# A change to a kernel

A Trainium2 kernel in raw Bass. Each change is traced through the code before it is run; then its result is given, and at the end why.

## The inputs

From the reference program:

~~~python
D_MODEL = 1024
BATCH = 1
SEQ = 256
DEPTH = 1
CTX_LEN = 256
GRID_W = 64
A_HEADS = 4
A_DK = 128
A_DV = 128
A_KW = A_HEADS * A_DK
A_VW = A_HEADS * A_DV
A_CHUNK = 64
B_GROUPS = 4
B_GW = 128
B_W = B_GROUPS * B_GW
B_CHUNK = 2 * GRID_W
D_FF = -(-8 * D_MODEL // (3 * 256)) * 256
N_MOD = 6
EPS = 1e-6
CTX_STATE_COLS = 2 * A_KW + A_VW
SPLIT_IDX = (A_KW, 2 * A_KW, 2 * A_KW + A_VW, 3 * A_KW + A_VW, 3 * A_KW + 2 * A_VW,
             3 * A_KW + 2 * A_VW + B_W, 3 * A_KW + 2 * A_VW + 2 * B_W,
             3 * A_KW + 2 * A_VW + 2 * B_W + D_MODEL)
IN_COLS = 3 * A_KW + 2 * A_VW + 2 * B_W + 2 * D_MODEL
DEPTH_2 = 2
GLA_HEADS = 4
GLA_DK = 128
GLA_DV = 256
GLA_GATE_RANK = 16
GLA_GATE_TAU = 16.0
GLA_CHUNK = 64
GLA_PROJ = GLA_HEADS * (2 * GLA_DK + 2 * GLA_DV) + GLA_GATE_RANK
SWA_HEADS = 16
SWA_KV_HEADS = 4
SWA_GROUP = SWA_HEADS // SWA_KV_HEADS
SWA_HEAD_DIM = 64
SWA_WINDOW = 128
SWA_BLOCK = 128
ROT_DIM = SWA_HEAD_DIM // 4
ROPE_THETA = 500000.0
def setup_inputs(seed=0):
    out = dict(first_inputs(seed))
    for name, value in second_inputs(seed + 1).items():
        if name != "x":
            out[name + "_2"] = value
    return out
def setup_inputs(seed=0):
    import zlib
    import numpy as np
    out = dict(_drawn_inputs(seed))
    spreads = {}
    factors = {'ctx': 6.684,
     'c_ctx': 8.0,
     'b_mod': 3.808,
     'g_norm_a': 3.344,
     'ln_v_g': 5.54,
     'ln_v_b': 8.0,
     'b_s': 3.652,
     'norm_g_2': 3.778,
     'gla_b_g2_2': 4.394,
     'gla_norm_g_2': 7.933,
     'kv_mod_b_2': 6.692,
     'kv_norm_g_2': 8.0,
     'swa_sinks_2': 64.0,
     'final_norm_g_2': 8.841}
    for name, (base, spread) in spreads.items():
        noise = np.random.default_rng([zlib.crc32(name.encode()), seed]).standard_normal(out[name].shape)
        drawn = base * np.exp(spread * noise) if base else spread * noise
        out[name] = __import__('jax').numpy.asarray(drawn.astype(out[name].dtype))
    for name, factor in factors.items():
        out[name] = (out[name] * factor).astype(out[name].dtype)
    return out
~~~

## The kernel

This version passes the check below. Parts that the changes do not touch are left out, as marked.

~~~python
from contextlib import ExitStack
import numpy as np
from concourse import bass, mybir
D, T, P, KT = 1024, 256, 128, 8
FF = 2816
FT = FF // P
HEADS, CHUNK, NCH = 4, 64, 4
RING = 4
SLOT = 2048
EXPERTS, PH, TOPK = 16384, 8, 16
EPS = 1e-6
PAIRS = EXPERTS // (2 * P)
# ... lines 13 to 28 left out
class Counts:
    def __init__(self, sems):
        self.sems = sems
# ... lines 32 to 34 left out
        return n if self.i is None or name not in self.rates else n + self.i * self.rates[name]
    def skip(self, name, n):
        self.seen[name] = self.seen.get(name, 0) + n
# ... lines 38 to 68 left out
def build(nc, a, out):
    f32, u32, i32 = mybir.dt.float32, mybir.dt.uint32, mybir.dt.int32
    ALU, ACT, AX = mybir.AluOpType, mybir.ActivationFunctionType, mybir.AxisListType
    MUL, ADD, SUB = ALU.mult, ALU.add, ALU.subtract
    ctx = ExitStack()
    with ctx:
# ... lines 75 to 79 left out
        H = sb("H", [P, KT, 2 * T])
        ring_at = nc.sbuf_base
        ring = sb("ring", [P, RING, SLOT])
        xT = sb("xT", [P, KT, T])
        f32r = mybir.dt.float32r
        h_split = nc.alloc_sbuf_tensor_at("h_split", [P, 2, KT, T], f32r, offset=h_at)
# ... lines 86 to 93 left out
        modc = sb("modc", [P, 64])
        kvm = sb("kvm", [P, 16])
        cact = sb("cact", [P, 24])
        gain = sb("gain", [P, 2, 8])
# ... lines 98 to 100 left out
        macc = sb("macc", [P, 3, T])
        arena_at = nc.sbuf_base
# ... lines 103 to 107 left out
        def slot(n):
            return ring[:, n % RING, :]
# ... lines 110 to 116 left out
        def kt(ap, k=KT):
            return ap.rearrange("p (k t) -> p k t", k=k)
        hT = H[:, :, :].rearrange("p k t -> p (k t)")[:, 0:KT * T].rearrange("p (k t) -> p k t", k=KT)
        hT2 = H[:, :, :].rearrange("p k t -> p (k t)")[:, KT * T:2 * KT * T].rearrange("p (k t) -> p k t", k=KT)
        Hc, Hx = H[:, :, 0:T], H[:, :, T:2 * T]
        ident, ones, iota = C("ident"), C("ones"), C("iota")
        BK = [ctx.enter_context(nc.psum_tensor(f"bank{i}", [P, 512], f32)) for i in range(8)]
        NAMES = (["consts_in", "x_in", "ctx_in", "mix_in", "sub_in", "wgl_in", "pos_in", "wg2_in", "cact", "act_step", "dve_step",
                  "mod_acc", "mod_v", "mod_turn", "mod_bank", "proj", "turn", "bank4", "bank5", "sq", "ms", "var", "std", "h",
                  "q_hi", "q_lo", "hi", "split", "lb", "gate", "gates_f", "logf", "expo", "exps", "lin_in",
                  "scores", "masked", "dstate", "state", "o_sum", "o_bank0", "o_bank1", "osq", "oms", "ovar", "ostd",
                  "o_done", "wctx", "s0", "s0_in", "vln", "sgu", "merged", "rows", "y_out", "out_done", "trig",
# ... lines 129 to 135 stand in the diff
        M1 = cut([("fg0", 2048), ("fg1", 2048), ("cum0", 2048), ("cum1", 2048),
                  ("qi0", 1024), ("qi1", 1024), ("ki0", 1024), ("ki1", 1024), ("qd0", 1024), ("qd1", 1024),
                  ("kd0", 1024), ("kd1", 1024), ("tA", 1024), ("tB", 1024), ("q", 1024), ("og", 1024), ("u", 1024),
                  ("vN", 2048), ("vS", 1024), ("sc", 1024), ("kN", 512), ("St", 1536), ("S0", 1024),
                  ("oT", 1024), ("dec", 32), ("stat", 32)] + MIX_SIZES)
        mix_in = arena[:, 31808 - 2048:31808 - 2048 + 2560]
# ... lines 142 to 147 stand in the diff
        wd_split = nc.alloc_sbuf_tensor_at("wd_split", [P, 2, 2, SLOT], f32r, offset=arena_at + 4 * (after_m2 + 2 * FT * T))
        M3 = cut([("cum0", 1024), ("qi0", 1024), ("ki0", 1024), ("kd0", 1024), ("tA", 1024), ("q", 1024), ("k", 1024),
# ... lines 150 to 155 stand in the diff
                    ("cand2", 512), ("cv", 128), ("ci", 128), ("ca", 128), ("cb", 128), ("caf", 128), ("cbf", 128),
                    ("sel", 768), ("eq", 2048), ("hP", 2048)]
        M5_AT = 32768 - sum(n for _, n in M5_SIZES)
        M5 = cut([("gated", M5_AT)] + M5_SIZES)
        G = arena[:, :].rearrange("p (i t) -> p i t", i=P)
# ... lines 161 to 168 left out
        hP = M5["hP"].rearrange("p (k t) -> p k t", k=KT)
# ... lines 170 to 187 left out
        SECTIONS = ([(a["w_mod"], 1, "mod_v" if n in OWN else "mod_acc", 1) for n in range(8)]
# ... lines 189 to 199 left out
                    + [(a["gla_qk"], 1, "proj", 2), (a["kv_mod"], 1, "mod_acc", 1)] * 4
                    + [(a["gla_v"], 1, "proj", 2), (a["kv_mod"], 1, "mod_acc", 1)] * 4
                    + [(a["gla_og"], 4, "proj", 2), (a["gla_out"], 4, "proj", 2)]
                    + peer_sections(0)
# ... lines 204 to 216 stand in the diff
                QUERY.append(range(n, n + panels))
            n += panels if signal is not None else 0
        LOADS_BEFORE, PROJ_BEFORE, loads, n = [], [], [0, 0], 0
        projs = 0
        for _, panels, signal, per in SECTIONS:
# ... lines 222 to 252 left out
        def _(sync):
# ... lines 254 to 257 left out
            sync.dma_start(xT[:, :, :], a["xT"]).then_inc(sems["x_in"], 16)
# ... lines 259 to 326 left out
        def _(pe):
            e = Counts(sems)
            mm = pe.matmul
            panel = [0]
            def next_panel():
                n = panel[0]
                pe.wait_ge(sems[f"loaded{n % RING}"], e.more(f"loaded{n % RING}", 16))
                panel[0] += 1
                return slot(n)
            def ring_bank():
                b = 4 + e.tile % 2
                if e.refill(f"bank{b}"):
                    pe.wait_ge(sems[f"bank{b}"], e.freed(f"bank{b}"))
                e.tile += 1
                return BK[b]
# ... lines 342 to 348 left out
                    pe.wait_ge(sems["mod_row"], len(done))
# ... lines 350 to 371 left out
                        pe.wait_ge(sems["mod_row"], q - 2)
# ... lines 373 to 375 left out
                own_turned(1).then_inc(sems["mod_cols"], 1)
# ... lines 377 to 382 left out
            def mod_between(n):
                while between["turned"] < between["summed"]:
                    m = between["turned"]
                    pe.wait_ge(sems["mod_acc"], e.more("mod_acc"))
                    for j in range(2):
                        c = (between["first"] + m) * 2 + j
                        last = mm(BK[6][:, c:c + 1], macc[:, m % 2, j * P:(j + 1) * P], ones[:, 0:1], start=True, stop=True)
                    last.then_inc(sems["mod_turn"], 1)
                    between["turned"] += 1
                between["summed"] += n
                for _ in range(n):
                    e.skip(f"loaded{panel[0] % RING}", 16)
                    panel[0] += 1
# ... lines 396 to 403 left out
            def fresh(k, blocks=1, name="h"):
                pe.wait_ge(sems[name], e.more(name, blocks))
            def proj_cols(panels, rhs, width, ks=KT, tiles=2, cols=P, first=False, name="h"):
                for n in range(panels):
                    w = next_panel().rearrange("p (k c) -> p k c", k=ks)
                    for j in range(tiles):
                        bank = ring_bank()
                        for k in range(ks):
                            if first and n == 0 and j == 0:
                                fresh(k, int(first), name)
                            last = mm(bank[:, 0:width], w[:, k, j * P:(j + 1) * P], rhs(k), start=(k == 0), stop=(k == ks - 1))
                        last.then_inc(sems["proj"], 1)
            def proj_rows(panels, lhs, tts):
                for _ in range(panels):
                    w = next_panel().rearrange("p (k c) -> p k c", k=KT)
                    for tt in range(tts):
                        bank = ring_bank()
                        for k in range(KT):
                            last = mm(bank[:, 0:2 * P], lhs(k, tt), w[:, k, :], start=(k == 0), stop=(k == KT - 1))
                        last.then_inc(sems["proj"], 1)
# ... lines 424 to 535 left out
                    last.then_inc(sems["proj"], 1)
# ... lines 537 to 557 left out
                            last.then_inc(sems["proj"], 1)
# ... lines 559 to 647 left out
            def x_tiles(n):
                for _ in range(n):
# ... lines 650 to 654 left out
                    for k in range(KT):
                        half = slice(m % 2 * P, m % 2 * P + P)
# ... lines 657 to 660 left out
                    last.then_inc(sems["proj"], 1)
# ... lines 662 to 675 left out
                    last.then_inc(sems["s0"], 1)
# ... lines 677 to 715 left out
            pe.wait_ge(sems["o_done"], e.more("o_done"))
            oT = kt(M1["oT"], 4)
# ... lines 718 to 732 left out
            def up(p):
                w = wd_split[:, p % 2, :, :].rearrange("p s (k c) -> p s k c", k=KT)
                banks = []
                def part(j, a_, b_, first, last_one):
# ... lines 737 to 744 left out
                        last.then_inc(sems["proj"], 1)
                pe.wait_ge(sems["up_hi"], 2 * p + 2)
                if p == 0:
                    pe.wait_ge(sems["up_lo"], 1)
# ... lines 749 to 758 left out
                            pe.wait_ge(sems["up_lo"], p + 1)
# ... lines 760 to 766 left out
            def down(n, j, d, a_, b_):
# ... lines 768 to 773 left out
                pe.wait_ge(sems["hf_lo"], n + 1)
                for j in range(2):
                    pe.wait_ge(sems["wd_hi"], 2 * n + j + 1)
                    for a_, b_ in ((0, 0), (0, 1), (1, 0)):
                        if a_ == 1:
                            pe.wait_ge(sems["wd_lo"], 2 * n + j + 1)
# ... lines 780 to 785 left out
            pe.wait_ge(sems["hf_lo"], FT // 2)
            pe.wait_ge(sems["wd_hi"], FT)
            pe.wait_ge(sems["wd_lo"], FT)
            for d in range(KT):
# ... lines 790 to 792 left out
                if d % 2:
                    last.then_inc(sems["down"] if d < 7 else sems["rows"], 1)
            for k in range(KT):
# ... lines 796 to 798 left out
                    pe.wait_ge(sems["var"], e.freed("var"))
                mm(BK[7][:, 0:T], ones, hT[:, k, :], start=(k == 0), stop=(k == KT - 1), skip_group_check=True)
# ... lines 801 to 810 stand in the diff
            for h in range(HEADS):
# ... lines 812 to 834 stand in the diff
            pe.wait_ge(sems["lin_in"], e.more("lin_in"))
# ... lines 836 to 848 left out
                lin_out(M3, h, 1, 2, v3, None)
# ... lines 850 to 857 stand in the diff
            kq_panel = [None]
            def kq_tile(m, h):
                if m % 2 == 0:
                    kq_panel[0] = next_panel().rearrange("p (k c) -> p k c", k=KT)
# ... lines 862 to 866 left out
                last.then_inc(sems["proj"], 1)
            def rot(n, back):
                pe.wait_ge(*e.tile_out(back))
                src = kS[:, n, :] if n < 4 else qS[:, n - 4, :]
# ... lines 871 to 881 left out
                last.then_inc(sems["proj"], 1)
# ... lines 883 to 894 left out
                    pe.wait_ge(sems["att_sfree"], e.more("att_sfree"))
# ... lines 896 to 942 left out
        def _(act):
            e = Counts(sems)
            A = act.activation
            def evac(name, dst, func, width=T, split=None, **kw):
# ... lines 947 to 949 left out
                src = BK[b][:, 0:width]
# ... lines 951 to 962 stand in the diff
            def norm(src, dst, shift, name=None):
                squares(src, dst, name)
                std_root()
                if shift is not None:
                    for k in range(KT):
                        act.wait_ge(sems["hs"], e.more("hs"))
                        A(dst[:, k, :], dst[:, k, :], ACT.Identity, bias=modc[:, shift + k:shift + k + 1]).then_inc(sems["h"], 1)
# ... lines 970 to 978 left out
            def lin_copy(m, h, E):
                oT, osq = kt(m["oT"], 4 * E), kt(m["osq"] if E == 2 else m["tA"], 4 * E)
                act.wait_ge(sems["o_sum"], e.more("o_sum"))
                src = BK[2 + h % 2][:, 0:E * T].rearrange("p (x t) -> p x t", x=E)
                A(oT[:, h * E:(h + 1) * E, :], src, ACT.Copy)
                A(osq[:, h * E:(h + 1) * E, :], src, ACT.Square).then_inc(sems[f"o_bank{h % 2}"], 1)
            def lin_root(root_buf):
                act.wait_ge(sems["ovar"], e.more("ovar"))
                A(root_buf, root_buf, ACT.Sqrt).then_inc(sems["ostd"], 1)
            def peer(l, scale_col, shift):
                def hi_q(h):
                    m = QUERY[l][h]
                    act.wait_ge(sems[f"loaded{m % RING}"], 16 * (m // RING + 1 + (PAIRS * l if m % RING < 2 else 0)))
# ... lines 992 to 1002 stand in the diff
                    A(h_split[:, 0, k, :], hP[:, k, :], ACT.Identity, bias=modc[:, shift + k:shift + k + 1]).then_inc(sems["h"], 1)
# ... lines 1004 to 1006 left out
                def hi(b):
                    r, j = b // 2 % 2, b % 2
                    if j == 0:
                        act.wait_ge(sems[f"loaded{r}"], e.more(f"loaded{r}", 16))
                    return r, j
                def hi_u(b):
                    r, j = hi(b)
                    A(t_split[:, 1 - j, 0, :].rearrange("p (k c) -> p k c", k=KT),
                      ring[:, r, :].rearrange("p (k j c) -> p j k c", k=KT, j=2)[:, j], ACT.Copy).then_inc(sems["hi"], 1)
# ... lines 1016 to 1060 left out
                        act.wait_ge(sems["proj"], done + b - 1)
# ... lines 1062 to 1116 left out
                    act.wait_ge(sems["hs"], e.more("hs"))
# ... lines 1118 to 1125 left out
                act.wait_ge(sems["cums"], e.more("cums"))
# ... lines 1127 to 1129 left out
                last.then_inc(sems["wexp"], 1)
# ... lines 1131 to 1194 left out
            act.wait_ge(sems["vvar"], e.more("vvar"))
# ... lines 1196 to 1199 left out
            e.tiles("proj", 16)
            def hi_up(p):
                m = UP[p]
                act.wait_ge(sems[f"loaded{m % RING}"], 16 * (m // RING + 1))
                for j in range(2):
                    half = slice(j * D, (j + 1) * D)
                    A(wd_split[:, p % 2, 0, half], slot(m)[:, half], ACT.Copy).then_inc(sems["up_hi"], 1)
# ... lines 1207 to 1212 left out
                act.wait_ge(sems["hs"], e.more("hs"))
# ... lines 1214 to 1216 left out
            def hf_hi(n):
                A(hf_split[:, 0, 2 * n:2 * n + 2, :], hf[:, 2 * n:2 * n + 2, :], ACT.Copy).then_inc(sems["hf_hi"], 1)
            def hi_down(n):
                m = DOWN[n]
                act.wait_ge(sems[f"loaded{m % RING}"], 16 * (m // RING + 1))
                for j in range(2):
                    half = slice(j * D, (j + 1) * D)
                    A(wd_split[:, n % 2, 0, half], slot(m)[:, half], ACT.Copy).then_inc(sems["wd_hi"], 1)
# ... lines 1225 to 1234 left out
                e.tiles("proj", 2)
                act.wait_ge(sems["proj"], e.seen["proj"])
# ... lines 1237 to 1243 left out
            hf_hi(FT // 2 - 1)
            for n in range(2, FT // 2):
# ... lines 1246 to 1251 stand in the diff
                A(hT2[:, k, :], xT[:, k, :], ACT.Square, scale=V("g_final")[:, k:k + 1]).then_inc(sems["sq"], 1)
# ... lines 1253 to 1261 stand in the diff
            A(M3["glT"][0:16, :], BK[evac_gl][0:16, 0:T], ACT.Copy).then_inc(sems[f"bank{evac_gl}"], 1)
            zA, zB = kt(M3["zA"], 4), kt(M3["zB"], 4)
# ... lines 1264 to 1267 left out
            A(M3["zB"], M3["zA"], ACT.Abs).then_inc(sems["act_step"], 1)
            act.wait_ge(sems["act_step"], e.stepped())
            A(M3["zB"], M3["zB"], ACT.Exp, scale=-1.0).then_inc(sems["act_step"], 1)
            act.wait_ge(sems["act_step"], e.stepped())
# ... lines 1272 to 1277 stand in the diff
            A(M3["ki0"], M3["cum0"], ACT.Exp, scale=-tau)
            A(M3["kd0"], M3["tA"], ACT.Exp, scale=tau)
            A(M3["dec"][:, 0:16].rearrange("p (h c) -> p h c", h=4), chunks(M3["cum0"])[:, :, :, CHUNK - 1], ACT.Exp,
# ... lines 1281 to 1294 stand in the diff
            for h in range(HEADS):
                if h + 1 < HEADS:
                    lin_turned(M3, h + 1, 1)
                    if h < 2:
                        og_tiles(1)
                lin_copy(M3, h, 2)
# ... lines 1301 to 1306 stand in the diff
            def shifts(dst, cols):
                for k in range(KT):
                    act.wait_ge(sems["hs"], e.more("hs"))
                    A(dst[:, k, :], dst[:, k, :], ACT.Identity, bias=cols[:, k:k + 1]).then_inc(sems["h"], 1)
            shifts(hT, kvm)
            for g in range(4):
                evac("proj", kt(M4["kS"], 4)[:, g, :], ACT.Copy)
                if g == 0:
                    act.wait_ge(sems["trig"], e.more("trig"))
                    A(M4["sinT"], M4["ang"][:, 0:T], ACT.Sin)
                    A(M4["cosT"], M4["ang"][:, T:2 * T], ACT.Sin, scale=-1.0, bias=C("half_pi")).then_inc(sems["rope_in"], 1)
# ... lines 1318 to 1364 left out
        def _(dve):
            e = Counts(sems)
            TT, TS, STT = dve.tensor_tensor, dve.tensor_scalar, dve.scalar_tensor_tensor
# ... lines 1368 to 1372 left out
            panel = [0]
# ... lines 1374 to 1379 left out
                    dve.tensor_copy(mod_rows[0:2, n * 2 * P:(n + 1) * 2 * P], BK[q % 4][0:2, 0:2 * P]).then_inc(sems["mod_row"], 1)
# ... lines 1381 to 1407 left out
                dve.wait_ge(sems["mod_cols"], 1)
# ... lines 1409 to 1413 left out
            def mod_between(n, c_col):
                for _ in range(n):
                    r, m = panel[0] % RING, mods[0]
                    panel[0] += 1
                    dve.wait_ge(sems[f"loaded{r}"], e.more(f"loaded{r}", 16))
                    w = ring[:, r, :].rearrange("p (k c) -> p k c", k=KT)
                    if m > 1:
                        dve.wait_ge(sems["mod_turn"], m - 1)
                    mods[0] += 1
                    acc = macc[:, m % 2, :]
                    TS(acc, w[:, 0, :], cact[:, c_col:c_col + 1], None, MUL).then_inc(sems["dve_step"], 1)
                    dve.wait_ge(sems["dve_step"], e.stepped())
                    for k in range(1, KT):
                        ins = STT(acc, w[:, k, :], cact[:, c_col + k:c_col + k + 1], acc, MUL, ADD)
                        if k < KT - 1:
                            ins.then_inc(sems["dve_step"], 1)
                            dve.wait_ge(sems["dve_step"], e.stepped())
                    ins.then_inc(sems["mod_acc"], 1)
# ... lines 1432 to 1445 left out
            def norm(src, dst, g, shift):
# ... lines 1447 to 1451 left out
                for k in range(KT):
                    ins = STT(dst[:, k, :], src[:, k, :], g[:, k:k + 1], nrm[:, 0, :], MUL, MUL)
                    if shift:
                        ins.then_inc(sems["hs"], 1)
                if not shift:
                    ins.then_inc(sems["h"], KT)
            def residual(name, gate, mods_behind=(), also={}):
                for k in range(KT):
                    bank, free = ring_tile(name)
                    STT(xT[:, k, :], bank[:, 0:T], modc[:, gate + k:gate + k + 1], xT[:, k, :], MUL, ADD).then_inc(free, 1)
                    if k in mods_behind:
                        used(1)
                        mod_between(1, 16)
                    if k in also:
# ... lines 1466 to 1472 stand in the diff
                    dve.wait_ge(sems["scores"], e.more("scores"))
                    if h >= 2:
                        dve.wait_ge(sems["o_sum"], lins[0] + h - 1)
                    for d in range(dirs):
                        for hf in range(2):
                            rows, cols = slice(64 * hf, 64 * hf + 64), slice(64 * hf, 64 * hf + 64)
                            src = BK[h % 2][:, :].rearrange("p (q n) -> p q n", q=4)
                            ins = dve.copy_predicated(sc[rows, h % 2, 2 * d:2 * d + 2, cols],
                                                      masks[rows, d, :, :], src[rows, 2 * d:2 * d + 2, cols])
                    ins.then_inc(sems["masked"], 1)
                    for d in range(dirs):
                        dve.wait_ge(sems["dstate"], e.more("dstate"))
                        for r in range(3):
                            c = r if d == 0 else NCH - 1 - r
                            dec = m["dec"][:, d * 16 + h * 4 + c:d * 16 + h * 4 + c + 1]
                            b, col = BK[6 + c % 2], c // 2 * E * P
                            before = s0(d, h) if r == 0 else state(m, h, d, r - 1, dirs, E)
                            if before is None:
                                ins = dve.tensor_copy(state(m, h, d, r, dirs, E), b[:, col:col + E * P])
                            else:
                                ins = STT(state(m, h, d, r, dirs, E), before, dec, b[:, col:col + E * P], MUL, ADD)
                            if r < 2:
# ... lines 1495 to 1500 stand in the diff
                dve.wait_ge(sems["oms"], e.more("oms"))
                for pair in range(2):
                    ins = TS(root_buf[:, pair * 512:(pair + 1) * 512], BK[pair][:, :], 1.0 / dv, EPS, MUL, ADD)
                ins.then_inc(sems["ovar"], 1)
                dve.wait_ge(sems["ostd"], e.more("ostd"))
                dve.reciprocal(root_buf, root_buf).then_inc(sems["dve_step"], 1)
                dve.wait_ge(sems["dve_step"], e.stepped())
            def normed(root_buf, dv):
                oT = kt(M1["oT"], 4)
                roots(root_buf, dv)
                for h in range(HEADS):
                    ins = STT(oT[:, h, :], oT[:, h, :], V("g_norm_a")[:, 0:1], root_buf[:, h * T:(h + 1) * T], MUL, MUL)
# ... lines 1513 to 1518 stand in the diff
                    dve.wait_ge(*og_out[b])
                    STT(oT[:, b, :], oT[:, b, :], V("gla_norm_g")[:, b % 2:b % 2 + 1], og[:, b, :], MUL, MUL).then_inc(sems["dve_step"], 1)
# ... lines 1521 to 1525 left out
                roots(root_buf, dv)
                for b in range(8):
# ... lines 1528 to 1533 stand in the diff
                norm(xT, hP, gain[:, 0, :], True)
                for k in range(KT):
                    dve.wait_ge(sems["h"], H_PEER[l] * KT + k + 1)
                    STT(h_split[:, 1, k, :], hP[:, k, :], modc[:, 24 + k:25 + k], h_split[:, 0, k, :].bitcast(f32), ADD, SUB
                        ).then_inc(sems["h_lo"], 1)
# ... lines 1539 to 1574 left out
                def rank(tt, name, k):
# ... lines 1576 to 1604 left out
                    elif name == "where":
                        half, part = k // 3, k % 3
# ... lines 1607 to 1635 left out
                def gate(g, blocks):
                    dve.wait_ge(sems["g_store"], GROUPS * l + g + 1)
                    part = G[:, 0:blocks, 4 * g:4 * g + 4]
                    TT(part, part, BK[6 + g % 2][:, :].rearrange("p (t i) -> p i t", t=4)[:, 0:blocks, :], MUL
                       ).then_inc(sems["g_gate"], 1)
                def mix(b):
# ... lines 1642 to 1645 left out
                    part = arena[:, b * T:b * T + n]
# ... lines 1647 to 1659 left out
                e.tiles("proj", 16)
# ... lines 1661 to 1666 left out
                        e.tiles("proj", 1)
# ... lines 1668 to 1745 left out
                STT(Hc[:, k, :], ctxT[:, k, :], gain[:, 1, k:k + 1], macc[:, 0, :], MUL, MUL).then_inc(sems["hs"], 1)
                ins = STT(Hx[:, k, :], xT[:, k, :], gain[:, 0, k:k + 1], nrm[:, 0, :], MUL, MUL)
                ins.then_inc(sems["hs"], 1)
            dve.wait_ge(sems["hs"], 2 * KT)
# ... lines 1750 to 1762 left out
                ins.then_inc(sems["cums"], 1)
                TS(fg[d], fg[d], -1.0, 1.0, MUL, ADD).then_inc(sems["dve_step"], 1)
                dve.wait_ge(sems["cums"], d + 1)
# ... lines 1766 to 1777 left out
            e.tiles("proj", 4)
# ... lines 1779 to 1786 left out
            e.tiles("proj", 4)
# ... lines 1788 to 1794 left out
                dve.wait_ge(sems["wexp"], e.more("wexp"))
# ... lines 1796 to 1809 left out
                dve.wait_ge(sems["s0"], e.more("s0"))
                dve.tensor_copy(S0[:, d, :, :], BK[3 + 4 * (1 - d)][:, :].rearrange("p (h n) -> p h n", h=4)).then_inc(sems["s0_in"], 1)
            e.tiles("proj", 8)
            for _ in range(4):
                e.tiles("turn", 1)
                e.tiles("proj", 1)
# ... lines 1816 to 1831 left out
                e.tiles("proj", 1)
            e.tiles("proj", 4 + 4)
            e.tiles("turn", 6)
            v_out = e.tile_out()
            e.tiles("proj", 4 + 8)
# ... lines 1837 to 1846 left out
            TS(stat[:, 12:14], stat[:, 7:10:2], EPS, None, ADD).then_inc(sems["vvar"], 1)
            dve.wait_ge(sems["vstd"], e.more("vstd"))
# ... lines 1849 to 1869 left out
            e.tiles("proj", 4)
# ... lines 1871 to 1876 left out
                bank, free = ring_tile("proj")
# ... lines 1878 to 1882 left out
                bank, free = ring_tile("proj")
# ... lines 1884 to 1891 left out
            def lo_up(p):
                for j in range(2):
                    half = slice(j * D, (j + 1) * D)
                    dve.wait_ge(sems["up_hi"], 2 * p + j + 1)
                    ins = TT(wd_split[:, p % 2, 1, half], slot(UP[p])[:, half], wd_split[:, p % 2, 0, half].bitcast(f32), SUB)
                ins.then_inc(sems["up_lo"], 1)
# ... lines 1898 to 1904 left out
                    ).then_inc(sems["h_lo"], 1)
            hf = kt(M2["hf"], FT)
            sil = M2["sil"].rearrange("p (b j t) -> p b j t", b=2, j=2)
            def hf_lo(n):
                dve.wait_ge(sems["hf_hi"], n + 1)
                part = slice(2 * n, 2 * n + 2)
                TT(hf_split[:, 1, part, :], hf[:, part, :], hf_split[:, 0, part, :].bitcast(f32), SUB).then_inc(sems["hf_lo"], 1)
            def lo_down(n):
                for j in range(2):
                    half = slice(j * D, (j + 1) * D)
                    dve.wait_ge(sems["wd_hi"], 2 * n + j + 1)
                    TT(wd_split[:, n % 2, 1, half], slot(DOWN[n])[:, half], wd_split[:, n % 2, 0, half].bitcast(f32), SUB
                       ).then_inc(sems["wd_lo"], 1)
            for n in range(FT // 2):
                e.tiles("proj", 2)
# ... lines 1920 to 1927 left out
                    bank, free = ring_tile("proj")
# ... lines 1929 to 1943 left out
            for k in range(KT):
                if k % 2 == 0:
                    dve.wait_ge(*((sems["down"], k // 2 + 1) if k < 6 else (sems["rows"], FT // 2)))
                STT(xT[:, k, :], BK[k // 2][:, k % 2 * T:(k % 2 + 1) * T], modc[:, 40 + k:41 + k], xT[:, k, :], MUL, ADD
                    ).then_inc(sems["x_new"], 1)
            dve.wait_ge(sems["x_new"], KT)
            mod_out(0, 48, V("mod_b_2")[:, 0:48])
            STT(gain[:, 0, :], modc[:, 8:16], 1.0, V("norm_g_2")[:, 0:8], ADD, MUL).then_inc(sems["modulated"], 1)
            dve.wait_ge(sems["modulated"], 1)
            TT(gain[:, 0, :], gain[:, 0, :], V("g_final"), MUL).then_inc(sems["dve_step"], 1)
            dve.wait_ge(sems["dve_step"], e.stepped())
            dve.wait_ge(sems["ms"], e.more("ms"))
            TS(nrm[:, 0, :], BK[7][:, 0:T], 1.0 / D, EPS, MUL, ADD).then_inc(sems["dve_step"], 1)
            dve.wait_ge(sems["dve_step"], e.stepped())
            STT(nrm[:, 1, :], nrm[:, 0, :], float(EPS * D), BK[7][:, T:2 * T], MUL, ADD).then_inc(sems["var"], 1)
            dve.wait_ge(sems["std"], e.more("std"))
# ... lines 1960 to 1966 stand in the diff
            for k in range(KT):
                ins = STT(xT[:, k, :], xT[:, k, :], V("g_final")[:, k:k + 1], nrm[:, 0, :], MUL, MUL)
# ... lines 1969 to 1971 left out
            dve.wait_ge(sems["zln"], e.more("zln"))
            STT(M3["cum0"], M3["zA"], 0.0, M3["zB"], ALU.min, SUB).then_inc(sems["dve_step"], 1)
# ... lines 1974 to 1979 left out
            x4 = chunks(M3["cum0"])
            TT(chunks(M3["tA"]), x4[:, :, :, CHUNK - 1:CHUNK].broadcast_to([P, 4, NCH, CHUNK]), x4, SUB).then_inc(sems["expo"], 1)
# ... lines 1982 to 1987 stand in the diff
            dve.wait_ge(*e.tile_out())
            dve.wait_ge(sems["exps"], e.more("exps"))
            TT(M3["qi0"], M3["qi0"], M3["q"], MUL)
# ... lines 1991 to 1998 stand in the diff
            og_out = []
            for turns, tiles in ((1, 1), (1, 1), (1, 1), (1, 1), (0, 4)):
                e.tiles("turn", turns)
# ... lines 2002 to 2009 stand in the diff
            STT(gain[:, 1, :], modc[:, 8:16], 1.0, V("norm_g_2")[:, 16:24], ADD, MUL)
            STT(gain[:, 0, :], kvm[:, 8:16], 1.0, V("kv_norm_g"), ADD, MUL).then_inc(sems["modulated"], 1)
            dve.wait_ge(sems["modulated"], 2)
# ... lines 2013 to 2035 left out
                STT(hT2[:, k, :], xT[:, k, :], gain[:, 1, k:k + 1], nrm[:, 0, :], MUL, MUL).then_inc(sems["hs"], 1)
            kS, qS, tR = kt(M4["kS"], 4), kt(M4["qS"], 8), M4["tR"].rearrange("p (b t) -> p b t", b=2)
            def rope(n):
                dst = kS[:, n, :] if n < 4 else qS[:, n - 4, :]
# ... lines 2040 to 2047 left out
            e.tiles("proj", 1)
            for n in range(3):
                e.tiles("proj", 1)
                rope(n)
            e.tiles("proj", 1)
            rope(3)
            e.tiles("proj", 1)
# ... lines 2055 to 2068 left out
                dve.wait_ge(sems["att_sfree"], h + 1)
# ... lines 2070 to 2086 left out
                    e.tiles("proj", 1)
# ... lines 2088 to 2101 left out
        def _(pool):
            e = Counts(sems)
            pool.dma_start(subT, a["subT"][0]).then_inc(sems["sub_in"], 16)
            pool.wait_ge(sems["modulated"], 1)
            pool.dma_start(wgl, a["gla_gl"]).then_inc(sems["wgl_in"], 16)
            pool.dma_start(M3["wg2"][0:16, :], a["gla_wg2"]).then_inc(sems["wg2_in"], 16)
            def lo_q(l, h):
                for j in range(2):
                    half = slice(j * D, (j + 1) * D)
# ... lines 2111 to 2118 left out
            pool.wait_ge(sems["modulated"], 2)
# ... lines 2120 to 2204 left out
~~~

## The check

Each version is built for the chip and then run in the instruction-level simulator with its race detector on. The run must end, and the outputs must be finite and agree with the reference within bounds. A version can fail by a data race, a semaphore race, a deadlock, NaN or inf, wrong values, a read of memory that it has not written, or a refusal by the build. The simulator fills memory that was never written with NaN and refuses most reads of bytes that still belong to an earlier tile.

## Change 1, to the kernel above

~~~diff
--- before.py
+++ after.py
@@ -129,7 +129,7 @@
                   "roped", "rope_in", "att_s", "att_max", "att_exp", "att_p", "att_o", "att_bank0", "att_bank1",
                   "peer_sm", "peer_ex", "routes", "ranked", "rank_bank0", "rank_bank1", "rank_bank2", "rank_bank3",
                   "p2", "p2_act", "square", "g_mm", "g_gate", "g_store", "negated", "mixed", "w_hi", "w_ready", "w_free0", "vpad",
-                  "mod_row", "mod_cols", "att_sfree", "hs", "vvar", "vstd", "modulated", "wexp", "cums", "zln", "up_hi", "up_lo", "h_lo", "hf_hi", "hf_lo", "wd_hi", "wd_lo", "down", "x_new", "xstd", "mod_in0", "mod_in1"]
+                  "mod_row", "mod_cols", "att_sfree", "hs", "vvar", "vstd", "modulated", "wexp", "cums", "zln", "up_hi", "up_lo", "h_lo", "hf_hi", "hf_lo", "wd_hi", "wd_lo", "down", "x_new", "xstd", "gla_hi", "gla_lo", "wgl_hi", "wgl_lo", "o_hi", "o_lo", "mod_in0", "mod_in1"]
                  + [f"loaded{i}" for i in range(RING)])
         sems = {n: ctx.enter_context(nc.semaphore(n)) for n in NAMES}
         block = ctx.enter_context(nc.Block())
@@ -142,6 +142,7 @@
         W_ = {0: M1["St"][:, 0:1024], 1: M1["oT"]}
         mod_rows = M1["fg0"]
         own_sums = M1["fg1"][:, 0:1024].rearrange("p (n s c) -> p n s c", n=2, s=2)
+        ring_lo = nc.alloc_sbuf_tensor_at("ring_lo", [P, RING, SLOT], f32r, offset=ring_at)
         M2 = cut([("hf", FT * T), ("sil", 1024)])
         after_m2 = FT * T + 1024
         hf_split = nc.alloc_sbuf_tensor_at("hf_split", [P, 2, FT, T], f32r, offset=arena_at + 4 * after_m2)
@@ -150,6 +151,10 @@
                   ("og", 2048), ("vN", 2048), ("sc", 1024), ("kN", 512), ("St", 1536), ("oT", 2048), ("dec", 32),
                   ("glT", 256), ("zA", 1024), ("zB", 1024), ("wg2", 512), ("osq", 2048), ("wgl", 128)])
         wgl = M3["wgl"].rearrange("p (k r) -> p k r", k=8)
+        g_hi = nc.alloc_sbuf_tensor_at("g_hi", [P, 2, SLOT], f32r, offset=arena_at + 4 * 26112)
+        wgl_split = nc.alloc_sbuf_tensor_at("wgl_split", [P, 2, KT, 16], f32r, offset=arena_at + 4 * 30208)
+        o_hi = nc.alloc_sbuf_tensor_at("o_hi", [P, KT, T], f32r, offset=arena_at + 4 * 9216)
+        o_lo = nc.alloc_sbuf_tensor_at("o_lo", [P, KT, T], f32r, offset=arena_at + 4 * 14336)
         M4 = cut([("kS", 1024), ("vS", 512), ("vP", 2048), ("cosT", 256), ("sinT", 256), ("qS", 2048), ("tR", 512),
                   ("sS", 768), ("pS", 768), ("pT", 768), ("oS", 2048), ("am", 64), ("ang", 1024), ("pos", 256), ("band", 384)])
         M5_SIZES = [("sm", 64), ("qT", 4096), ("s2", 256), ("topv", 512), ("topi", 512), ("topif", 256), ("cand", 512),
@@ -204,13 +209,17 @@
                     + [(a["kv_k"], 2, "proj", 2), (a["kv_v"], 1, "proj", 2),
                        (a["swa_q"], 4, "proj", 2), (a["swa_out"], 4, "proj", 2)]
                     + peer_sections(1))
-        UP, DOWN, n = [], [], 0
+        GLA_DRAM = [a[name] for name in ("gla_qk", "gla_v", "gla_og", "gla_out")]
+        GLA, UP, DOWN, n = [], [], [], 0
         for dram, panels, signal, _ in SECTIONS:
+            if dram in GLA_DRAM:
+                GLA += range(n, n + panels)
             if dram is a["w_up"]:
                 UP += range(n, n + panels)
             if dram is a["w_down"]:
                 DOWN += range(n, n + panels)
             n += panels if signal is not None else 0
+        GL_H = 3
         QUERY, n = [], 0
         for _, panels, signal, _ in SECTIONS:
             if signal == "q_lo":
@@ -801,10 +810,16 @@
                 last = mm(BK[7][:, T:2 * T], ones, hT2[:, k, :], start=False, stop=(k == KT - 1), skip_group_check=True)
             last.then_inc(sems["ms"], 1)
             pe.wait_ge(sems["wgl_in"], e.more("wgl_in", 16))
+            pe.wait_ge(sems["wgl_hi"], 1)
             bank = ring_bank()
-            for k in range(KT):
-                fresh(k)
-                last = mm(bank[0:16, 0:T], wgl[:, k, :], hT[:, k, :], start=(k == 0), stop=(k == KT - 1))
+            for a_, b_ in ((0, 0), (1, 0), (0, 1)):
+                if a_ == 1:
+                    pe.wait_ge(sems["wgl_lo"], 1)
+                for k in range(KT):
+                    if a_ == 0:
+                        fresh(k, 1, "h_lo" if b_ else "h")
+                    last = mm(bank[0:16, 0:T], wgl_split[:, a_, k, :], h_split[:, b_, k, :],
+                              start=(a_ == b_ == k == 0), stop=(b_ == 1 and k == KT - 1))
             last.then_inc(sems["turn"], 1)
             pe.wait_ge(sems["wg2_in"], e.more("wg2_in", 16))
             pe.wait_ge(*e.tile_out())
@@ -812,23 +827,38 @@
                 bank = ring_bank()
                 mm(bank[:, 0:T], M3["wg2"][0:16, h * P:(h + 1) * P], M3["glT"][0:16, :], start=True, stop=True).then_inc(sems["turn"], 1)
             mod_start(0)
-            for _ in range(4):
-                proj_cols(1, lambda k: hT[:, k, :], T)
+            def gla_tile(p, j):
+                if j == 0:
+                    pe.wait_ge(sems["gla_hi"], 2 * p + 2)
+                    e.skip(f"loaded{panel[0] % RING}", 16)
+                    panel[0] += 1
+                wh = g_hi[:, p % 2, :].rearrange("p (k c) -> p k c", k=KT)
+                wl = ring_lo[:, GLA[p] % RING, :].rearrange("p (k c) -> p k c", k=KT)
+                part = slice(j * P, (j + 1) * P)
+                bank = ring_bank()
+                for w, b_ in ((wh, 0), (wh, 1), (wl, 0)):
+                    if w is wl and j == 0:
+                        pe.wait_ge(sems["gla_lo"], p + 1)
+                    for k in range(KT):
+                        if p == 12 and j == 0 and w is wh:
+                            fresh(k, 1, "o_lo" if b_ else "o_hi")
+                        if p < 4 or 8 <= p < 12:
+                            lhs, rhs = w[:, k, part], h_split[:, b_, k, :]
+                        elif p < 8:
+                            lhs, rhs = h_split[:, b_, k, part], w[:, k, :]
+                        else:
+                            lhs, rhs = w[:, k, part], (o_lo if b_ else o_hi)[:, k, :]
+                        last = mm(bank[:, 0:T], lhs, rhs, start=(w is wh and b_ == k == 0), stop=(w is wl and k == KT - 1))
+                last.then_inc(sems["proj"], 1)
+            for p in range(8):
+                for j in range(2):
+                    gla_tile(p, j)
                 mod_between(1)
-            for _ in range(4):
-                proj_rows(1, lambda k, tt: hT[:, k, tt * P:(tt + 1) * P], 2)
-                mod_between(1)
-            og_panel = [None, 0]
+            og_now = [0]
             def og_tiles(n):
                 for _ in range(n):
-                    j = og_panel[1] % 2
-                    if j == 0:
-                        og_panel[0] = next_panel().rearrange("p (k c) -> p k c", k=KT)
-                    bank = ring_bank()
-                    for k in range(KT):
-                        last = mm(bank[:, 0:T], og_panel[0][:, k, j * P:(j + 1) * P], hT[:, k, :], start=(k == 0), stop=(k == KT - 1))
-                    last.then_inc(sems["proj"], 1)
-                    og_panel[1] += 1
+                    gla_tile(8 + og_now[0] // 2, og_now[0] % 2)
+                    og_now[0] += 1
             vN3 = M3["vN"].rearrange("p (t n) -> p t n", t=2)
             def v3(tt, h):
                 return vN3[:, tt, h * 2 * P:(h + 1) * 2 * P]
@@ -850,8 +880,9 @@
             og_tiles(1)
             lin_squares(M3, 2)
             og_tiles(4)
-            o8 = kt(M3["oT"], 8)
-            proj_cols(4, lambda k: o8[:, k, :], T, first=True, name="o_done")
+            for p in range(12, 16):
+                for j in range(2):
+                    gla_tile(p, j)
             peer(0)
             norm(hT)
             kS, qS = kt(M4["kS"], 4), kt(M4["qS"], 8)
@@ -951,12 +982,20 @@
                 if split:
                     src = src.rearrange("p (t n) -> p t n", t=split)
                 A(dst, src, func, **kw).then_inc(sems[f"bank{b}"], 1)
-            def squares(src, dst, name):
+            def squares(src, dst, name, behind={}):
                 for k in range(KT):
                     if name:
                         e.tiles(name, 1)
                         act.wait_ge(*e.tile_out())
                     A(dst[:, k, :], src[:, k, :], ACT.Square).then_inc(sems["sq"], 1)
+                    if k in behind:
+                        behind[k]()
+            def hi_g(p):
+                m = GLA[p]
+                act.wait_ge(sems[f"loaded{m % RING}"], 16 * (m // RING + 1))
+                for j in range(2):
+                    half = slice(j * D, (j + 1) * D)
+                    A(g_hi[:, p % 2, half], slot(m)[:, half], ACT.Copy).then_inc(sems["gla_hi"], 1)
             def std_root():
                 act.wait_ge(sems["var"], e.more("var"))
                 A(nrm[:, 1, :], nrm[:, 0, :], ACT.Sqrt).then_inc(sems["std"], 1)
@@ -992,11 +1031,19 @@
                     for j in range(2):
                         half = slice(j * D, (j + 1) * D)
                         A(q_split[:, h % 2, 0, half], slot(m)[:, half], ACT.Copy).then_inc(sems["q_hi"], 1)
+                def split_14():
+                    hi_g(14)
+                    hi_q(0)
+                def split_15():
+                    hi_g(15)
+                    hi_q(1)
                 if l == 0:
                     act.wait_ge(sems["o_done"], 1 + 8)
-                hi_q(0)
-                hi_q(1)
-                squares(xT, hP, "proj")
+                    squares(xT, hP, "proj", {1: split_14, 3: split_15})
+                else:
+                    hi_q(0)
+                    hi_q(1)
+                    squares(xT, hP, "proj")
                 std_root()
                 for k in range(KT):
                     act.wait_ge(sems["hs"], e.more("hs"))
@@ -1246,6 +1293,7 @@
                 act.wait_ge(sems["rows"], n - 1)
                 hi_down(n)
             e.skip("rows", FT // 2)
+            hi_g(0)
             for k in range(KT):
                 act.wait_ge(sems["x_new"], k + 1)
                 A(hT[:, k, :], xT[:, k, :], ACT.Square)
@@ -1253,9 +1301,12 @@
             act.wait_ge(sems["var"], e.more("var"))
             A(nrm[:, 1, :], nrm[:, 1, :], ACT.Sqrt, scale=1.0 / D).then_inc(sems["std"], 1)
             A(nrm[:, 0, :], nrm[:, 0, :], ACT.Sqrt).then_inc(sems["xstd"], 1)
+            act.wait_ge(sems["wgl_in"], 16)
+            A(wgl_split[:, 0, :, :], wgl, ACT.Copy).then_inc(sems["wgl_hi"], 1)
             for k in range(KT):
                 act.wait_ge(sems["hs"], e.more("hs"))
-                A(hT[:, k, :], hT[:, k, :], ACT.Identity, bias=modc[:, k:k + 1]).then_inc(sems["h"], 1)
+                A(h_split[:, 0, k, :], hT2[:, k, :], ACT.Identity, bias=modc[:, k:k + 1]).then_inc(sems["h"], 1)
+            hi_g(1)
             evac_gl = 4 + e.tile % 2
             e.tile += 1
             act.wait_ge(sems["turn"], e.more("turn"))
@@ -1272,6 +1323,8 @@
             A(M3["zB"], M3["zB"], ACT.Ln, bias=ones[:, 0:1]).then_inc(sems["zln"], 1)
             for h in range(4):
                 evac("proj", kt(M3["q"], 4)[:, h, :], ACT.Copy, scale=float(P) ** -0.5)
+                if h % 2:
+                    hi_g(2 + h // 2)
             act.wait_ge(sems["expo"], e.more("expo"))
             tau = 1.0 / 16.0
             A(M3["qi0"], M3["cum0"], ACT.Exp, scale=tau)
@@ -1281,14 +1334,19 @@
               scale=tau).then_inc(sems["exps"], 1)
             for h in range(4):
                 evac("proj", kt(M3["k"], 4)[:, h, :], ACT.Copy)
+                if h % 2:
+                    hi_g(4 + h // 2)
             vN3 = M3["vN"].rearrange("p (t n) -> p t n", t=2)
             for c in range(4):
                 for tt in range(2):
                     evac("proj", vN3[:, tt, c * 2 * P:(c + 1) * 2 * P], ACT.Copy)
+                hi_g(6 + c)
             og_now = [0]
             def og_tiles(n):
                 for _ in range(n):
                     evac("proj", kt(M3["og"], 8)[:, og_now[0], :], ACT.Silu)
+                    if og_now[0] % 2 and og_now[0] < 7:
+                        hi_g(10 + og_now[0] // 2)
                     og_now[0] += 1
             lin_turned(M3, 0, 1)
             og_tiles(1)
@@ -1301,6 +1359,10 @@
             og_tiles(1)
             lin_root(M3["zA"])
             og_tiles(4)
+            for b in range(KT):
+                act.wait_ge(sems["o_done"], 1 + b + 1)
+                A(o_hi[:, b, :], kt(M3["oT"], 8)[:, b, :], ACT.Copy).then_inc(sems["o_hi"], 1)
+            hi_g(13)
             peer(0, 32, 24)
             squares(xT, hT, "turn")
             std_root()
@@ -1466,7 +1528,7 @@
                         also[k]()
                 dve.wait_ge(*e.tile_out())
             lins = [0, 0]
-            def lin(m, dirs, E, root_buf, dv, s0, last_steps):
+            def lin(m, dirs, E, root_buf, dv, s0, last_steps, behind=None):
                 sc = m["sc"].rearrange("p (b q n) -> p b q n", b=2, q=4)
                 oT = kt(m["oT"], 4 * E)
                 for h in range(HEADS):
@@ -1495,6 +1557,8 @@
                                 ins.then_inc(sems["dve_step"], 1)
                                 dve.wait_ge(sems["dve_step"], e.stepped())
                         ins.then_inc(sems["state"], 1)
+                    if behind is not None:
+                        behind(h)
                 lins[0] += HEADS
                 last_steps(root_buf, dv)
             def roots(root_buf, dv):
@@ -1513,6 +1577,15 @@
                 ins.then_inc(sems["dve_step"], 1)
                 dve.wait_ge(sems["dve_step"], e.stepped())
                 TT(M1["oT"], M1["oT"], M1["og"], MUL).then_inc(sems["o_done"], 1)
+            def lo_g(p):
+                for j in range(2):
+                    half = slice(j * D, (j + 1) * D)
+                    dve.wait_ge(sems["gla_hi"], 2 * p + j + 1)
+                    ins = TT(ring_lo[:, GLA[p] % RING, half], slot(GLA[p])[:, half], g_hi[:, p % 2, half].bitcast(f32), SUB)
+                ins.then_inc(sems["gla_lo"], 1)
+            def o_rest(b):
+                dve.wait_ge(sems["o_hi"], b + 1)
+                TT(o_lo[:, b, :], kt(M3["oT"], 8)[:, b, :], o_hi[:, b, :].bitcast(f32), SUB).then_inc(sems["o_lo"], 1)
             def gated(root_buf, dv):
                 oT, og = kt(M3["oT"], 8), kt(M3["og"], 8)
                 def gate_block(b):
@@ -1528,6 +1601,12 @@
                     if b >= 4:
                         dve.wait_ge(sems["dve_step"], gate_block(b))
                     TT(oT[:, b, :], oT[:, b, :], root_buf[:, b // 2 * T:(b // 2 + 1) * T], MUL).then_inc(sems["o_done"], 1)
+                    if b == 1:
+                        lo_g(12)
+                    if b:
+                        o_rest(b - 1)
+                o_rest(7)
+                lo_g(13)
             iota16 = iota[:, 0:16].unsqueeze(1).broadcast_to([P, P, 16])
             def peer(l):
                 make_gain(0, 32, V("norm_g_2")[:, (2 * l + 1) * 8:(2 * l + 2) * 8])
@@ -1960,7 +2039,14 @@
             dve.reciprocal(macc[:, 2, :], nrm[:, 1, :]).then_inc(sems["dve_step"], 1)
             dve.wait_ge(sems["dve_step"], e.stepped())
             for k in range(KT):
-                STT(hT[:, k, :], xT[:, k, :], gain[:, 0, k:k + 1], macc[:, 2, :], MUL, MUL).then_inc(sems["hs"], 1)
+                STT(hT2[:, k, :], xT[:, k, :], gain[:, 0, k:k + 1], macc[:, 2, :], MUL, MUL).then_inc(sems["hs"], 1)
+            dve.wait_ge(sems["wgl_hi"], 1)
+            TT(wgl_split[:, 1, :, :], wgl, wgl_split[:, 0, :, :].bitcast(f32), SUB).then_inc(sems["wgl_lo"], 1)
+            for k in range(KT):
+                dve.wait_ge(sems["h"], GL_H * KT + k + 1)
+                STT(h_split[:, 1, k, :], hT2[:, k, :], modc[:, k:k + 1], h_split[:, 0, k, :].bitcast(f32), ADD, SUB
+                    ).then_inc(sems["h_lo"], 1)
+            lo_g(0)
             dve.wait_ge(sems["xstd"], 1)
             dve.reciprocal(nrm[:, 0, :], nrm[:, 0, :]).then_inc(sems["dve_step"], 1)
             dve.wait_ge(sems["dve_step"], e.stepped())
@@ -1982,6 +2068,8 @@
             dve.memset(M3["sc"], 0.0).then_inc(sems["dve_step"], 1)
             dve.wait_ge(sems["dve_step"], e.stepped())
             for n in range(4):
+                if n:
+                    lo_g(n + 1)
                 used(1)
                 mod_between(1, 16)
             e.tiles("proj", 8)
@@ -1991,8 +2079,10 @@
             TT(M3["ki0"], M3["ki0"], M3["k"], MUL)
             TT(M3["kd0"], M3["kd0"], M3["k"], MUL).then_inc(sems["lin_in"], 1)
             for n in range(4):
+                lo_g(n + 5)
                 used(1)
                 mod_between(1, 16)
+            lo_g(9)
             mod_out(0, 16, V("kv_mod_b"), dst=kvm)
             used(4)
             e.tiles("proj", 8)
@@ -2002,8 +2092,13 @@
                 for _ in range(tiles):
                     e.tiles("proj", 1)
                     og_out.append(e.tile_out())
-            lin(M3, 1, 2, M3["zA"], 2 * P, lambda d, h: None, gated)
-            residual("proj", 16)
+            def behind_gated(h):
+                if h == 0:
+                    lo_g(10)
+                if h == 3:
+                    lo_g(11)
+            lin(M3, 1, 2, M3["zA"], 2 * P, lambda d, h: None, gated, behind_gated)
+            residual("proj", 16, also={1: lambda: lo_g(14), 3: lambda: lo_g(15)})
             used(4)
             peer(0)
             mod_out(0, 48, V("mod_b_2")[:, 48:96])
~~~

### Trace

1. Hunks in order.
 - Names: six semaphores, gla_hi/lo, wgl_hi/lo, o_hi/lo.
 - `ring_lo`: an f32r view over the ring.
 - `g_hi` at arena float 26112, `wgl_split` at 30208, `o_hi` at 9216, `o_lo` at 14336.
 - `GLA` panel list; `GL_H = 3`.
 - PE: gate projection in three passes over `wgl_split`/`h_split`; `gla_tile(p, j)` for 16 panels replaces `proj_cols`, `proj_rows` and the og and out loops.
 - ACT: `squares(..., behind)`, `hi_g`, reordered `hi_q` in `peer(0)`, `h_split` written from `hT2`, `hi_g` calls, `o_hi` copies.
 - DVE: `lin(..., behind)`, `lo_g`, `o_rest`, calls in `gated`, `hT2` norm, `wgl_split[:, 1]`, `h_split[:, 1]`, `lo_g` calls in the loops and the residual.

2. Space for `g_hi`. M2 is 5632 + 1024 = 6656 floats, `hf_split` takes 11264 to reach 17920, and `wd_split` takes 8192 to reach 26112. `g_hi` covers 26112 to 30208 and `wgl_split` 30208 to 30464. Taking `cut` to pack from 0, M3 ends at 21408, so neither new buffer meets M2, its splits or M3. In M5, `eq` (28672 to 30720) overlaps both, but the DVE's peer work follows the residual, which consumes every tile of panels 12 to 15.

3. `o_hi` and `o_lo`. The M3 sums give vN = 9216 to 11264 and oT = 14336 to 16384, so `o_hi` is vN and `o_lo` is oT in place. ACT writes `o_hi[b]` after `o_done >= b + 2`. The roots precede `o_done` and wait for `oms`, which PE issues after the heads have read vN. `o_rest(b)` reads oT[b] and writes it at the same addresses after `o_hi >= b + 1`, so the copy is done. This closes. Where `q_split` lies is left out.

4. `h_split`. By its shape and the name `h_at`, it lies over H: half 0 is hT and half 1 is hT2. DVE writes `hT2[k]` and raises `hs`; ACT reads it into half 0 and raises `h`; DVE waits `h >= 24 + k + 1` and rewrites half 1 in place. PE waits `h`, then `h_lo`, block by block. The earlier `ms` reads of hT and hT2 finished before `var`. The lines giving the first 24 counts of `h` are partly left out; three groups of eight agree with two mixer halves plus one feed-forward norm.

5. Gate projection. Pass order is (0,0), (1,0), (0,1); start falls on the first matmul only and stop on the last. `wgl_hi` comes from ACT after `wgl_in`, and `wgl_lo` from DVE after `wgl_hi`. The three products form one group in one bank. Closed.

6. ACT `hi_g` order: 0, 1; 2, 3 in the q loop; 4, 5 in the k loop; 6 to 9 in the v loop; 10, 11, 12 at og tiles 1, 3, 5; 13 after the `o_hi` loop; 14 and 15 in `squares`. All 16 appear. Is `g_hi[p % 2]` free? `hi_g(2)` follows the evacuation of q tile 1, so panel 0 is finished. `hi_g(9)` follows c = 3, panel 7. `hi_g(12)` follows og tile 5, panel 10. `hi_g(14)` follows residual tile 1, panel 12. Each reuse follows completion of panel p − 2.

7. DVE `lo_g` order. The calls added are `lo_g(0)` after the `h_lo` loop, then:
 `for n in range(4): if n: lo_g(n + 1)` giving 2, 3, 4;
 `lo_g(n + 5)` giving 5, 6, 7, 8;
 `lo_g(9)`; `behind_gated` giving 10 and 11; `gated` giving 12 and 13; the residual giving 14 and 15.
 Is panel 1 anywhere? At n = 0 the guard skips exactly `lo_g(1)`. The function is new, so unprinted unchanged lines cannot call it. The hunk headers agree: the 1960 hunk enters at shift 79 and adds 7, and 1982 maps to 2068, shift 86, so no added line lies between. There are 15 calls, each with one `gla_lo` increment.

8. Effect on PE: `if w is wl and j == 0: pe.wait_ge(sems["gla_lo"], p + 1)`. Does panel 1 stop at once? It needs `gla_lo >= 2`. DVE at n = 1 runs `lo_g(2)`, which needs `gla_hi >= 6`. ACT supplies that after q tiles 0 and 1, which panel 0 completed with `gla_lo = 1`. `GLA[2]` is four ring panels after `GLA[0]`, so its slot is freed by panel 0. Thus `lo_g(2)` brings the count to 2 and panel 1 goes on. The slot of `GLA[1]` still holds the whole weight, so its sum is nearly w_hi(h_hi + h_lo) + w·h_hi, about twice the right value.

9. Middle panels. Panel p now passes on the increment from `lo_g(p + 1)`, whose `hi_g(p + 1)` needs only panel p − 1.
 - Panel 3 passes on `lo_g(4)`, fed by the first two k tiles.
 - Panel 7 passes on `lo_g(8)`, fed after panel 6.
 - Panel 8 passes on `lo_g(9)`, fed after panel 7.
 - Panel 9 needs 10: `lo_g(10)` after head 0, fed by og tile 1.
 - Panel 10 needs 11: `lo_g(11)` after head 3, fed by og tile 3.
 - Panel 11 needs 12: `lo_g(12)` at b = 1, fed by og tile 5. Block 4 onward is gated inside that same loop, `if b >= 4`, so it does not come first.
 The kv_mod hand-offs also proceed: DVE's third kv_mod sum waits for the first kv_mod increment of `mod_turn`, which PE gives after panel 1.

10. Last panels. Panel 12 needs 13, and `lo_g(13)` is the thirteenth increment. Panel 13 needs 14: `lo_g(14)` at residual k = 1, fed by `hi_g(14)` after panel 12. Panel 14 needs 15: `lo_g(15)` at k = 3, fed after panel 13. Panel 15 needs `gla_lo >= 16`. The total is 15, and no later line increments it. PE stops inside tile (15, 0), after its w_hi products. DVE waits for residual tile 6, ACT's `squares` waits for the same tile, and sync cannot free that slot.

11. Could some race come first? The un-subtracted slot of panel 1 is read after `gla_hi >= 4`, which ACT raises after waiting for the load, so its bytes are ordered and written. `gla_lo` has one incrementing engine in queue order, and the Trainium skill's VectorE queue is strict FIFO, so the thresholds are met by definite increments. No unordered access shows in the printed lines.

12. Forecast: two faults follow from the skipped `lo_g(1)`. Panel 1's products are wrong, but only an output comparison would show it. The fifteen-against-sixteen count is certain on every schedule and stops the run before any output is complete. The result expected is a hang at the last output-projection panel.

Verdict before the run: it deadlocks (chance of passing: 2 in 100).

### Result

The version read memory that it had not written, or went out of bounds.

~~~text
RuntimeError: Attempt to read data for sbuf tensor ring_lo_53 (id: 25) accessed memory that's potentially conflicting with
  - ring (line 76, 
~~~

## Trying a fix

Steps 7 and 8 name it: `lo_g(1)` is never called. The refused read of `ring_lo_53` (id: 25) fits panel 1's `wl` pass: its slot still belongs to `ring` (line 76). The message is cut there. The refusal precedes step 10's hang; the repair must supply panel 1's subtraction and increment.

~~~diff
--- before.py
+++ after.py
@@ -2069,6 +2069,5 @@
             dve.wait_ge(sems["dve_step"], e.stepped())
             for n in range(4):
-                if n:
-                    lo_g(n + 1)
+                lo_g(n + 1)
                 used(1)
                 mod_between(1, 16)
~~~

The loop now makes calls 1 to 4, so all sixteen panels get a remainder and `gla_lo` reaches 16 in panel order. `lo_g(1)` waits only for `gla_hi >= 4`, which ACT supplies from `hi_g(1)` without needing panel 1's products, so no cycle appears. The remaining risk is a fault that the refusal hid: likely the place of `q_split` against `o_hi`, now that `hi_q(0)` runs between residual tiles, or the count behind `GL_H`. Chance of passing: 87 in 100.

The patched version passed the check.

The run confirms that panel 1 needed its own `lo_g` call: the refusal is gone, and no later fault appeared in the check; the patched version was not run on a chip. The patch cures the fault, adds the missing work and no extra order, and gives up nothing of the change. The pass bears out neither of the risks in the forecast. The forecast's place for `q_split` and its count behind `GL_H` rested on lines that are left out in whole or in part.

## Why change 1 failed

The deciding rule is the check's refusal of a read of bytes that still belong to an earlier tile: the bytes had to be written as `ring_lo` before they were read as `ring_lo`. Before the change `proj_cols` took the slot through `next_panel`, as `ring`, after its `loaded` wait, so one name served both the DMA and PE.

By the code, a chip would be harmed too (not run): panel 1's product would be roughly doubled, and panel 15 would wait without end.

The trace in hindsight. Steps 7 and 8 found the missing call and the exact read that it spoils, and the count of 15 increments is right. Step 11 went wrong: "The un-subtracted slot of panel 1 is read after `gla_hi >= 4`, … so its bytes are ordered and written." It assumed that a write as `ring` serves a read as `ring_lo`.

The printed code showed otherwise: `ring_lo` is a separate tensor made by `alloc_sbuf_tensor_at(..., offset=ring_at)`, and its only printed writer is `lo_g`.

Step 12 repeats the error in "only an output comparison would show it", and then names the hang at panel 15 as the result, though the refusal at panel 1 comes first. Step 8's "panel 1 goes on" holds for the semaphores only. The run never reached the hand-offs traced in step 9 for the panels after panel 1, nor the stop of step 10, and the verdict of a deadlock was wrong.

To carry over. Where two tensor names overlay the same bytes, ask which name last wrote the bytes being read; a shared counter may pass early and hide a skipped write. Here the simulator's refusal comes before any wrong value or a later count shortage can show.
